# Two-layer conditioned trunk with grouped attention, convolutions and gated projections

A Trainium2 kernel in Tile, and a series of changes to it. Each change is traced through the code, then its result is given.

The kernel runs 384 tokens through two layers, keeping the residual in `xT` and feeding TensorE with high and low float32r halves in `hhi` and `hlo`, so that each projection is three products accumulated in PSUM. Shift, scale and gate vectors live in `mods[layer, part]`, 16 columns by 2 groups; they come either from `gemv_block` units, popped from `scale_q` and `shift_q` or queued in `gemv_q` for `pump`, or from `mod_vector`, which sums weighted rows on VectorE and returns a closure `done` that transposes and reduces the sum. Both routes use the single PSUM slot of tag `gv`. The tile `mix` is reused: in layer 0 its first eight chunks hold tables and scratch until `attention0` has run, and then the gated projection outputs. Dependencies follow the order in which the code accesses the same bytes, while `first` and `later` change only scheduling priority.

## The inputs

The reference program's inputs, by name, type and shape:

~~~text
x_prompt: float32 [1, 128, 2048]
x_sample: float32 [1, 256, 2048]
cache_k0: float32 [1, 128, 2, 128]
cache_v0: float32 [1, 128, 2, 128]
cache_k1: float32 [1, 128, 2, 128]
cache_v1: float32 [1, 128, 2, 128]
c: float32 [1, 2048]
c_ctx: float32 [2048]
mod_w0: float32 [2048, 6144]
mod_b0: float32 [6144]
norm_g0: float32 [2048]
w_in0: float32 [2048, 5632]
conv_w0: float32 [31, 1024]
conv_b0: float32 [1024]
ln_g0: float32 [1024]
ln_b0: float32 [1024]
q_norm_g0: float32 [128]
k_norm_g0: float32 [128]
w_out0: float32 [2048, 2048]
mod_w1: float32 [2048, 6144]
mod_b1: float32 [6144]
norm_g1: float32 [2048]
w_in1: float32 [2048, 6656]
sink1: float32 [8]
short_w1: float32 [3, 1024]
w_out1: float32 [2048, 2048]
final_norm_g: float32 [2048]
~~~

## The kernel

This version passes the check below.

~~~python
from contextlib import ExitStack, contextmanager
import numpy as np
import concourse.bass as bass
import concourse.bacc as bacc
import concourse.tile as tile
from concourse import mybir
from concourse._compat import with_exitstack
from concourse.bass_utils import run_bass_kernel_spmd
F32 = mybir.dt.float32
F32R = mybir.dt.float32r
AF = mybir.ActivationFunctionType
ALU = mybir.AluOpType
AX = mybir.AxisListType
PSUM = bass.MemoryType.PSUM
SYNC = mybir.DependencyInfo(mybir.DependencyClass.Sync, mybir.DependencyReason.DATA)
NOSYNC = mybir.DependencyInfo(mybir.DependencyClass.NoSync, mybir.DependencyReason.DATA)
P = 128
D = 2048
KC = D // P
T = 384
TS = T + 2
NT = 3
SEQ = 128
DEC = 256
HD = 128
NH = 8
NKV = 2
CW = 1024
CONF = 31
HALF = CONF // 2
PADW = HALF + SEQ + HALF + DEC + HALF
CVW = PADW - 2 * HALF
S0 = SEQ + HALF
EPS = 1e-6
LATER = 4000
NRAW = 7
NHI = 3
NLO = 3
FILL = 3
RA = 1.5
RB = 1.1
GRID_W = 64
GROUPS = ((0, 0, SEQ), (1, SEQ, T))
@with_exitstack
def trunk(ctx: ExitStack, tc: tile.TileContext, d: dict, o: dict):
    nc = tc.nc
    const = ctx.enter_context(tc.tile_pool(name="const", bufs=1))
    big = ctx.enter_context(tc.tile_pool(name="big", bufs=1))
    wp = ctx.enter_context(tc.tile_pool(name="wp", bufs=NRAW))
    tmp = ctx.enter_context(tc.tile_pool(name="tmp", bufs=2))
    small = ctx.enter_context(tc.tile_pool(name="small", bufs=2))
    ps_acc = ctx.enter_context(tc.tile_pool(name="ps_acc", bufs=5, space=PSUM))
    ps_aux = ctx.enter_context(tc.tile_pool(name="ps_aux", bufs=2, space=PSUM))
    ps_gv = ctx.enter_context(tc.tile_pool(name="ps_gv", bufs=1, space=PSUM))
    def aux(name):
        return ps_aux.tile([P, 512], F32, tag="aux", name=name)
    def acc(name):
        return ps_acc.tile([P, 512], F32, tag="acc", name=name)
    ident = const.tile([P, P], F32, name="ident")
    nc.sync.dma_start(ident, d["ident"])
    vecs = const.tile([P, NV], F32, name="vecs")
    nc.scalar.dma_start(vecs, d["vecs"])
    def vec(name):
        at, n = VECS[name]
        return vecs[:, at:at + n]
    def vcol(name, i):
        return vec(name)[:, i:i + 1]
    ones = const.tile([P, 1], F32, name="ones")
    nc.vector.memset(ones, 1.0)
    mhalf = const.tile([P, 1], F32, name="mhalf")
    nc.vector.memset(mhalf, -0.5)
    cst = const.tile([P, 2 * KC + 30], F32, name="cst")
    nc.vector.memset(cst, 0.0)
    for g, name in enumerate(("c_ctx", "c")):
        nc.scalar.activation(cst[:, g:2 * KC:2], vec(name), AF.Silu)
    def side_load(dst, src):
        ins = nc.gpsimd.dma_start(dst, src).ins
        if order["hold"] is not None:
            tc.add_manual_dep(ins, order["hold"].name, SYNC, reason="side loads wait")
    order = {"last": None, "split": None, "hold": None}
    def sync_load(dst, src):
        ins = nc.sync.dma_start(dst, src).ins
        if order["last"] is not None:
            tc.add_manual_dep(ins, order["last"].name, NOSYNC, reason="load order")
        order["last"] = ins
    def load_w(w, k0, nk, f0, nf, raw=None):
        if raw is None:
            raw = wp.tile([P, nk, nf], F32, tag="raw", name="raw")
        sync_load(raw, w[:, k0:k0 + nk, f0:f0 + nf])
        return raw
    base = tc.cur_priority
    mods = {}
    ring = {"slots": [], "n": 0}
    def ring_slot():
        if not ring["slots"]:
            return None
        ring["n"] += 1
        return ring["slots"][ring["n"] % len(ring["slots"])]
    def gemv_block(w, f0, nf, stat, done):
        nk = 2048 // nf
        st = {}
        def unit(u):
            if u == 0:
                st["ps"] = ps_gv.tile([P, 512], F32, tag="gv", name="gv")
            ps = st["ps"]
            slot = ring_slot()
            if slot is not None:
                raws = [load_w(w, nk * u, nk, f0, nf, slot.rearrange("p (k f) -> p k f", f=nf))]
            else:
                raws = [load_w(w, nk * u + nk // 2 * i, nk // 2, f0, nf) for i in range(2)]
            for i in range(nk):
                g = i % 4
                k = nk * u + i
                raw = raws[i * len(raws) // nk]
                nc.tensor.matmul(ps[32 * g:32 * g + 32, :nf], lhsT=stat(k), rhs=raw[:, i % raw.shape[1], :],
                                 start=(k < 4), stop=(k >= KC - 4))
            if nk * (u + 1) == KC:
                gs = tmp.tile([P, 512], F32, tag="gs", name="gs", bufs=1)
                nc.scalar.copy(gs[:, :nf], ps[:, :nf])
                done(gs, ps)
        return [lambda u=u: unit(u) for u in range(KC // nk)]
    def mod_tile(layer, part):
        m = const.tile([P, KC, 2], F32, name=f"mod{layer}{part}")
        mods[layer, part] = m
        return m
    def mod_finish(layer, part, sl, parts):
        n = sl.stop - sl.start
        b = vec(f"mod_b{layer}")[:, 16 * part:16 * part + 16]
        gn = vec(f"norm_g{layer}")
        dst = mods[layer, part][:, sl, :]
        if parts is not None:
            nc.vector.tensor_reduce(dst, parts, AX.X, ALU.add)
        bb = b[:, sl].unsqueeze(2).broadcast_to([P, n, 2])
        nc.vector.tensor_tensor(dst, dst, bb, ALU.add)
        if part == 1:
            gg = gn[:, sl].unsqueeze(2).broadcast_to([P, n, 2])
            nc.vector.scalar_tensor_tensor(dst, dst, 1.0, gg, ALU.add, ALU.mult)
    def mod_part(layer, part, widths=(512, 512, 512, 512), f0=0):
        if (layer, part) not in mods:
            mod_tile(layer, part)
        def consume(f0, nf, gs, pc):
            n = nf // P
            for i in range(n):
                nc.tensor.transpose(pc[:, i * P:(i + 1) * P], gs[:, i * P:(i + 1) * P], ident)
            sl = slice(f0 // P, (f0 + nf) // P)
            mod_finish(layer, part, sl, pc[:, :nf].rearrange("p (k g r) -> p k r g", g=4, r=32)[:, :, 0:2, :])
        units = []
        for nf in widths:
            units += gemv_block(d[f"mod_w{layer}"][4 * part + f0 // 512], f0 % 512, nf, lambda k: cst[:, 2 * k:2 * k + 32],
                                lambda gs, ps, f0=f0, nf=nf: consume(f0, nf, gs, ps))
            f0 += nf
        return units
    def mod_vector(layer, part, j, av, ring):
        if (layer, part) not in mods:
            mod_tile(layer, part)
        w = d[f"mod_w{layer}"][4 * part + j]
        av = av.rearrange("p (g f) -> p g f", g=2)
        with later(LATER):
            for u in range(8):
                raw = ring[u % len(ring)].rearrange("p (k f) -> p k f", k=2)
                side_load(raw, w[:, 2 * u:2 * u + 2, :])
                for i in range(2):
                    k = 2 * u + i
                    for g in range(2):
                        if k == 0:
                            nc.vector.tensor_scalar(av[:, g], raw[:, i], cst[:, 2 * k + g:2 * k + g + 1], None, ALU.mult)
                        else:
                            nc.vector.scalar_tensor_tensor(av[:, g], raw[:, i], cst[:, 2 * k + g:2 * k + g + 1], av[:, g],
                                                           ALU.mult, ALU.add)
        def done():
            sl = slice(4 * j, 4 * j + 4)
            for g in range(2):
                pc = ps_gv.tile([P, 512], F32, tag="gv", name="gvt")
                for i in range(4):
                    nc.tensor.transpose(pc[:, i * P:(i + 1) * P], av[:, g, i * P:(i + 1) * P], ident)
                nc.vector.tensor_reduce(mods[layer, part][:, sl, g:g + 1], pc.rearrange("p (k c) -> p k c", k=4),
                                        AX.X, ALU.add)
            mod_finish(layer, part, sl, None)
        return done
    def pow_half(dst):
        nc.gpsimd.tensor_tensor(dst, dst, mhalf.broadcast_to([P, dst.shape[1]]), ALU.pow)
    def rstd_cols(parts, mean, name):
        ps = aux(name)
        for n, av in enumerate(parts):
            for t in range(NT):
                nc.tensor.matmul(ps[:, t:t + 1], lhsT=av[:, t * P:(t + 1) * P], rhs=ones[:, :1],
                                 start=(n == 0 and t == 0), stop=(n == len(parts) - 1 and t == NT - 1))
        rs = const.tile([P, NT], F32, name=name)
        nc.vector.tensor_scalar(rs, ps[:, :NT], 1.0 / mean, EPS, ALU.mult, ALU.add)
        pow_half(rs)
        return rs
    def by_token(rs, name):
        pb = aux(name)
        dgs = tmp.tile([P, T], F32, tag="wk", name="diag", bufs=4)
        for t in range(NT):
            dg = dgs[:, t * P:(t + 1) * P]
            nc.vector.tensor_scalar(dg, ident, rs[:, t:t + 1], None, ALU.mult)
            nc.tensor.matmul(pb[:, t * P:(t + 1) * P], lhsT=ones.broadcast_to([P, P]), rhs=dg, start=True, stop=True)
        return pb[:, :T]
    def rstd_rows(rs, name):
        pb = by_token(rs, name)
        rb = tmp.tile([P, T], F32, tag="rb", name="rb", bufs=1)
        nc.scalar.copy(rb, pb)
        return rb
    xT = big.tile([P, KC, T], F32, tag="bigA", name="xT")
    def square_sum():
        av = tmp.tile([P, T], F32, tag="sacc", name="sacc", bufs=1)
        def each(f):
            if f == 0:
                nc.scalar.activation(av, xT[:, f, :], AF.Square)
            else:
                s = tmp.tile([P, T], F32, tag="wk", bufs=4, name="sqf")
                nc.scalar.activation(s, xT[:, f, :], AF.Square)
                nc.gpsimd.tensor_tensor(av, av, s, ALU.add)
        return av, each
    hhi = big.tile([P, KC, TS], F32R, name="hhi")
    hlo = big.tile([P, KC, TS], F32R, name="hlo")
    def split(dst_hi, dst_lo, src):
        nc.scalar.copy(dst_hi, src)
        order["split"] = nc.vector.tensor_tensor(dst_lo, src, dst_hi.bitcast(F32), ALU.subtract).ins
    def make_h(layer, k):
        for g, c0, c1 in GROUPS:
            a = mods[layer, 1][:, k, g:g + 1]
            nc.scalar.activation(hhi[:, k, c0:c1], xT[:, k, c0:c1], AF.Copy, scale=a)
            nc.vector.scalar_tensor_tensor(hlo[:, k, c0:c1], xT[:, k, c0:c1], a, hhi[:, k, c0:c1].bitcast(F32),
                                           ALU.mult, ALU.subtract)
    def make_normed(k, rb):
        h = tmp.tile([P, T], F32, tag="wk", bufs=4, name="h32")
        for g, c0, c1 in GROUPS:
            nc.vector.scalar_tensor_tensor(h[:, c0:c1], xT[:, k, c0:c1], mods[0, 1][:, k, g:g + 1], rb[:, c0:c1],
                                           ALU.mult, ALU.mult)
        split(hhi[:, k, :T], hlo[:, k, :T], h)
    gemv_q = []
    fill_q = []
    bg = {"rate": 0.0, "due": 0.0}
    def pump():
        bg["due"] += bg["rate"]
        while bg["due"] >= 1.0 - 1e-6 and gemv_q:
            bg["due"] -= 1.0
            gemv_q.pop(0)()
    @contextmanager
    def first():
        p = tc.cur_priority
        tc.cur_priority = base
        try:
            yield
        finally:
            tc.cur_priority = p + 1
    @contextmanager
    def later(n):
        p = tc.cur_priority
        tc.cur_priority = p + n
        try:
            yield
        finally:
            tc.cur_priority = p + 1
    def drain(lst):
        while lst:
            lst.pop(0)()
    def load_split(w, k0, nk, nf):
        raw = load_w(w, k0, nk, 0, nf)
        hi = wp.tile([P, nk, nf], F32R, tag="whi", name="whi", bufs=NHI)
        lo = wp.tile([P, nk, nf], F32R, tag="wlo", name="wlo", bufs=NLO)
        split(hi, lo, raw)
        return hi, lo
    def tok_unit(pp, w, u, k_first, k_last):
        for hf in range(2):
            hi, lo = load_split(w, 4 * u + 2 * hf, 2, 512)
            for i in range(2):
                k = 4 * u + 2 * hf + i
                for t in range(NT):
                    tt = slice(t * P, (t + 1) * P)
                    for n, (x, y) in enumerate(((hhi, hi), (hhi, lo), (hlo, hi))):
                        nc.tensor.matmul(pp[t], lhsT=x[:, k, tt], rhs=y[:, i, :],
                                         start=(k == k_first and n == 0), stop=(k == k_last and n == 2))
    def proj_tok(w, evac, between=None, units=(0, 1, 2, 3), before=None):
        pp = [acc(f"pt{t}") for t in range(NT)]
        for u in units:
            if before:
                before(u)
            tok_unit(pp, w, u, 4 * units[0], 4 * units[-1] + 3)
            if between:
                between()
            else:
                pump()
        for t in range(NT):
            evac(t, pp[t])
    def proj_feat(w, evac, units=(0, 1), n=T):
        pp = [acc(f"pf{j}") for j in range(2)]
        for u in units:
            for hf in range(2):
                hi, lo = load_split(w, 8 * u + 4 * hf, 4, 256)
                for i in range(4):
                    k = 8 * u + 4 * hf + i
                    for j in range(2):
                        fj = slice(j * P, (j + 1) * P)
                        for m, (x, y) in enumerate(((hi, hhi), (hi, hlo), (lo, hhi))):
                            nc.tensor.matmul(pp[j][:, :n], lhsT=x[:, i, fj], rhs=y[:, k, :n],
                                             start=(k == 8 * units[0] and m == 0),
                                             stop=(k == 8 * units[-1] + 7 and m == 2))
                for _ in range(FILL):
                    if fill_q:
                        fill_q.pop(0)()
            pump()
        for j in range(2):
            evac(j, pp[j])
    rope = const.tile([P, 2, 2, HD], F32, name="rope")
    nsink = const.tile([P, NH], F32, name="nsink")
    sink = const.tile([P, NH], F32, name="sink")
    tables = {}
    def load_tables():
        side_load(rope, d["rope"])
        side_load(sink, d["sink1"].rearrange("(a f) -> a f", a=1).broadcast_to([P, NH]))
        nc.vector.tensor_scalar(nsink, sink, -1.0, None, ALU.mult)
    def gain_tables(room):
        grope = room[:, 2048:3072].rearrange("p (i s t c) -> p i s t c", i=2, s=2, t=2)
        gqk = room[:, 1792:2048].rearrange("p (i c) -> p i c", i=2)
        tables["q"] = (gqk, grope)
        for i, nm in enumerate(("q_norm_g0", "k_norm_g0")):
            side_load(gqk[:, i, :], d[nm].rearrange("(a f) -> a f", a=1).broadcast_to([P, HD]))
        for i in range(2):
            for t in range(2):
                nc.vector.tensor_tensor(grope[:, i, 0, t, :], rope[:, 0, t, :], gqk[:, i, :], ALU.mult)
                rv = rope[:, 1, t, :].rearrange("p (a b c) -> p a b c", a=2, b=2)
                gv = gqk[:, i, :].rearrange("p (a b c) -> p a b c", a=2, b=2)
                ov = grope[:, i, 1, t, :].rearrange("p (a b c) -> p a b c", a=2, b=2)
                for b in range(2):
                    nc.vector.tensor_tensor(ov[:, :, b, :], rv[:, :, b, :], gv[:, :, 1 - b, :], ALU.mult)
    def rope_apply(dst, src, nh, cos, sin, w):
        cb = cos.unsqueeze(1).broadcast_to([P, nh, HD])
        sv = src.rearrange("p h (a b c) -> p h a b c", a=2, b=2)
        wv = w.rearrange("p h (a b c) -> p h a b c", a=2, b=2)
        nv = sin.rearrange("p (a b c) -> p a b c", a=2, b=2)
        for b in range(2):
            nc.vector.tensor_tensor(wv[:, :, :, b, :], sv[:, :, :, 1 - b, :],
                                    nv[:, :, b, :].unsqueeze(1).broadcast_to([P, nh, 2, 32]), ALU.mult)
        nc.vector.tensor_tensor(dst, src, cb, ALU.mult)
        nc.vector.tensor_tensor(dst, dst, w, ALU.add)
    def qkv_state(layer):
        kT = big.tile([P, NKV, 512], F32, tag="kT", name="kT")
        v = big.tile([P, 4, NKV * HD], F32, tag="v", name="v")
        side_load(kT[:, :, P:2 * P], d[f"cache_k{layer}"])
        side_load(v[:, 1, :], d[f"cache_v{layer}"].rearrange("b s h d -> (b s) (h d)"))
        return kT, v
    def nat_tiles():
        return [big.tile([P, NH + NKV, HD], F32, tag="att", name=f"nat{t}", bufs=3) for t in range(NT)]
    KCOL = (0, 2 * P, 3 * P)
    VSLOT = (0, 2, 3)
    def qkv_tile(layer, t, kT, v, nat, mix, base):
        x = nat[t]
        scratch = mix[:, 8 - base:16 - base, :].rearrange("p c t -> p (c t)")
        sq = scratch[:, 0:1280].rearrange("p (h c) -> p h c", c=HD)
        w0 = 1792 if layer else 0
        rw = scratch[:, w0:w0 + 1280].rearrange("p (h c) -> p h c", c=HD)
        gqk, grope = tables["q"]
        if layer == 0:
            nc.scalar.activation(sq, x, AF.Square)
            ss = small.tile([P, NH + NKV], F32, tag="ss", name="ss")
            nc.vector.tensor_reduce(ss, sq, AX.X, ALU.add)
            nc.gpsimd.tensor_scalar(ss, ss, 1.0 / HD, EPS, ALU.mult, ALU.add)
            pow_half(ss)
            nc.vector.tensor_tensor(x, x, ss.unsqueeze(2).broadcast_to([P, NH + NKV, HD]), ALU.mult)
            for i, h0, h1 in ((1, NH, NH + NKV), (0, 0, NH)):
                xx = x[:, h0:h1, :]
                if t == 0:
                    nc.vector.tensor_tensor(xx, xx, gqk[:, i, :].unsqueeze(1).broadcast_to([P, h1 - h0, HD]), ALU.mult)
                else:
                    rope_apply(xx, xx, h1 - h0, grope[:, i, 0, t - 1, :], grope[:, i, 1, t - 1, :], rw[:, h0:h1, :])
        elif t > 0:
            rope_apply(x, x, NH + NKV, rope[:, 0, t - 1, :], rope[:, 1, t - 1, :], rw)
        if t == 0:
            side_load(o[f"new_k{layer}"].rearrange("b s h d -> (b s) h d"), x[:, NH:, :])
            side_load(o[f"new_v{layer}"].rearrange("b s h d -> (b s) (h d)"), v[:, 0, :])
        pk = aux("kT_ps")
        for h in range(NKV):
            nc.tensor.transpose(pk[:, h * P:(h + 1) * P], x[:, NH + h, :], ident)
        nc.scalar.copy(kT[:, :, KCOL[t]:KCOL[t] + P], pk[:, :2 * P].rearrange("p (h c) -> p h c", h=2))
        for q in range(2):
            pq = aux("qT_ps")
            for i in range(4):
                nc.tensor.transpose(pq[:, i * P:(i + 1) * P], x[:, 4 * q + i, :], ident)
            nc.scalar.activation(mix[:, base + 4 * q:base + 4 * q + 4, t * P:(t + 1) * P],
                                 pq.rearrange("p (h c) -> p h c", h=4), AF.Copy, scale=float(HD) ** -0.5)
    def attend(layer, t, kv, kT, v, mix, base):
        nk = 1 if t == 0 else 3
        c0 = 0 if t == 0 else P
        slots = (0,) if t == 0 else (1, 2, 3)
        h0 = base + 4 * kv
        nm = small.tile([P, 4], F32, tag="nm", name="nm")
        den = small.tile([P, 4], F32, tag="den", name="den")
        pr = big.tile([P, 4, 3 * P], F32, tag="att", name="pr", bufs=3)
        for h in range(4):
            ps = aux("s_ps")[:, :nk * P]
            nc.tensor.matmul(ps, lhsT=mix[:, h0 + h, t * P:(t + 1) * P], rhs=kT[:, kv, c0:c0 + nk * P],
                             start=True, stop=True)
            if layer == 1 and t > 0:
                sl = slice(2 * P, 3 * P) if t == 1 else slice(P, 2 * P)
                nc.vector.tensor_tensor(ps[:, sl], ps[:, sl], tables["tri"][:, t - 1, :], ALU.add)
            nc.vector.tensor_reduce(nm[:, h:h + 1], ps, AX.X, ALU.max, negate=True)
            if layer == 1:
                nc.vector.tensor_tensor(nm[:, h:h + 1], nm[:, h:h + 1], nsink[:, 4 * kv + h:4 * kv + h + 1], ALU.min)
            nc.scalar.activation(pr[:, h, :nk * P], ps, AF.Exp, bias=nm[:, h:h + 1], accum_out=den[:, h:h + 1])
        if layer == 1:
            se = small.tile([P, 4], F32, tag="se", name="se")
            nc.vector.tensor_tensor(se, nm, sink[:, 4 * kv:4 * kv + 4], ALU.add)
            nc.scalar.activation(se, se, AF.Exp)
            nc.vector.tensor_tensor(den, den, se, ALU.add)
        nc.vector.reciprocal(den, den)
        for h in range(4):
            nc.scalar.activation(pr[:, h, :nk * P], pr[:, h, :nk * P], AF.Copy, scale=den[:, h:h + 1])
        pT = big.tile([P, 3, 512], F32, tag="att", name="pT", bufs=3)
        for j in range(nk):
            pp = aux("pT_ps")
            for h in range(4):
                nc.tensor.transpose(pp[:, h * P:(h + 1) * P], pr[:, h, j * P:(j + 1) * P], ident)
            nc.scalar.copy(pT[:, j, :], pp)
        po = aux("o_ps")
        for j in range(nk):
            nc.tensor.matmul(po, lhsT=v[:, slots[j], kv * HD:(kv + 1) * HD], rhs=pT[:, j, :],
                             start=(j == 0), stop=(j == nk - 1))
        nc.scalar.copy(mix[:, h0:h0 + 4, t * P:(t + 1) * P], po.rearrange("p (h c) -> p h c", h=4))
    def qkv_evacs(v, nat, rs=None):
        def put(dst, ps, t):
            if rs is None:
                nc.scalar.copy(dst, ps)
            else:
                nc.scalar.activation(dst, ps, AF.Copy, scale=rs[:, t:t + 1])
        def ev_q(q):
            return lambda t, ps: put(nat[t][:, 4 * q:4 * q + 4, :], ps.rearrange("p (h c) -> p h c", h=4), t)
        def ev_kv(t, ps):
            put(nat[t][:, NH:, :], ps[:, :256].rearrange("p (h c) -> p h c", h=2), t)
            put(v[:, VSLOT[t], :], ps[:, 256:], t)
        return ev_q(0), ev_q(1), ev_kv
    def shift_bias(ps):
        b = small.tile([P, 2], F32, tag="sb", name="sb", bufs=4)
        nc.scalar.copy(b, ps[:, T:TS])
        return b
    def biased(out, ps, func, b):
        for g, c0, c1 in GROUPS:
            nc.scalar.activation(out[:, c0:c1], ps[:, c0:c1], func, bias=b[:, g:g + 1])
    def gate_mul(mix, base, bias=False):
        def ev(c):
            def go(j, ps):
                sg = tmp.tile([P, T], F32, tag="wk", bufs=4, name="sg")
                if bias:
                    biased(sg, ps, AF.Silu, shift_bias(ps))
                else:
                    nc.scalar.activation(sg, ps[:, :T], AF.Silu)
                m = mix[:, base + c + j, :]
                nc.vector.tensor_tensor(m, m, sg, ALU.mult)
            return go
        return ev
    def out_proj(layer, w, mix, units, each=None):
        gate = mods[layer, 2]
        for u in units:
            for k in range(8 * u, 8 * u + 8):
                split(hhi[:, k, :T], hlo[:, k, :T], mix[:, k, :])
        for fb in range(8):
            def ev(j, ps, fb=fb):
                f = 2 * fb + j
                for g, c0, c1 in GROUPS:
                    nc.vector.scalar_tensor_tensor(xT[:, f, c0:c1], ps[:, c0:c1], gate[:, f, g:g + 1], xT[:, f, c0:c1],
                                                   ALU.mult, ALU.add)
                if each:
                    each(f)
            proj_feat(w[fb], ev, units)
    w0 = d["wf0"]
    ring_a = big.tile([P, 3, 2048], F32, tag="bigB", name="ring")
    ring_b = big.tile([P, 8 * PADW], F32, tag="apad", name="ring2")
    ring["slots"] = [ring_a[:, 0], ring_a[:, 1], ring_a[:, 2], ring_b[:, :2048]]
    def q_unit(k):
        hi, lo = load_split(d["wq0"][0], k, 1, 1024)
        for b in range(2):
            for t in range(NT):
                tt = slice(t * P, (t + 1) * P)
                for n, (x, y) in enumerate(((hhi, hi), (hhi, lo), (hlo, hi))):
                    nc.tensor.matmul(pq[b][t], lhsT=x[:, k, tt], rhs=y[:, 0, 512 * b:512 * b + 512],
                                     start=(k == 0 and n == 0), stop=(k == KC - 1 and n == 2))
    widths = (256, 256, 512, 512, 512)
    scale_q = mod_part(0, 1, widths)
    pq = [[acc("q0") for t in range(NT)], [acc("q1"), acc("q1"), aux("q1")]]
    av, square = square_sum()
    k0 = 0
    for j, nf in enumerate(widths):
        n = nf // P
        with first():
            sync_load(xT[:, k0:k0 + n, :], d["xT"][:, k0:k0 + n, :])
            for _ in range(2048 // (2048 // nf * P)):
                scale_q.pop(0)()
            for k in range(k0, k0 + n):
                make_h(0, k)
        last = j == len(widths) - 1
        if last:
            for k in range(k0, KC):
                square(k)
        for k in range(k0, k0 + n):
            q_unit(k)
            if not last:
                square(k)
            elif k == k0 + 1:
                rs0 = rstd_cols([av], D, "rs0")
                rb0 = rstd_rows(rs0, "rb0")
        k0 += n
    order["hold"] = order["split"]
    load_tables()
    kT, v = qkv_state(0)
    nat = nat_tiles()
    eq0, eq1, ekv = qkv_evacs(v, nat, rs0)
    for t in range(NT):
        eq0(t, pq[0][t])
        eq1(t, pq[1][t])
    cw = const.tile([P, 8, 34], F32, name="cw")
    side_load(cw, d["cw"])
    order["hold"] = None
    shift_q = mod_part(0, 0)
    lead = [6, 5, 5, 0]
    def some_shifts():
        with first():
            for _ in range(lead.pop(0)):
                shift_q.pop(0)()
    proj_tok(d["wkv0"][0], ekv, between=some_shifts)
    ring["slots"] = []
    for k in range(KC):
        make_normed(k, rb0)
    mix = big.tile([P, KC, T], F32, tag="bigB", name="mix0")
    split(hhi[:, :, T:], hlo[:, :, T:], mods[0, 0])
    spare = mix[:, :8, :].rearrange("p c t -> p (c t)")
    gain_tables(spare)
    selb = spare[:, :256].rearrange("p (g c) -> p g c", g=2)
    side_load(selb, d["selb"])
    sst = spare[:, 1280:1792].rearrange("p (k c) -> p k c", c=32)
    nc.gpsimd.memset(sst, 0.0)
    nc.gpsimd.tensor_copy(sst[:, :, 0:2], mods[0, 0])
    def add_bias(b, gs, pb):
        for g, ts in ((0, (0,)), (1, (1, 2))):
            nc.tensor.matmul(pb, lhsT=selb[:, g, :], rhs=gs, start=True, stop=True)
            for t in ts:
                if b < 2:
                    x = nat[t][:, 4 * b:4 * b + 4, :]
                    nc.vector.tensor_tensor(x, x, pb.rearrange("p (h c) -> p h c", h=4), ALU.add)
                else:
                    x = nat[t][:, NH:, :]
                    nc.vector.tensor_tensor(x, x, pb[:, :256].rearrange("p (h c) -> p h c", h=2), ALU.add)
                    x = v[:, VSLOT[t], :]
                    nc.vector.tensor_tensor(x, x, pb[:, 256:], ALU.add)
    bias_q = [f for b in range(3) for f in
              gemv_block(d["wkv0" if b == 2 else "wq0"][0], 512 * (b % 2), 512, lambda k: sst[:, k, :], lambda gs, ps, b=b: add_bias(b, gs, ps))]
    apad = big.tile([P, 8, PADW], F32, tag="apad", name="apad")
    nc.gpsimd.memset(apad, 0.0)
    def attention0():
        for t in range(NT):
            qkv_tile(0, t, kT, v, nat, mix, 8)
        for t in range(NT):
            for kv in range(NKV):
                attend(0, t, kv, kT, v, mix, 8)
    def conv_steps(c):
        st = {}
        def tap(j):
            if j == 0:
                st["o"] = tmp.tile([P, CVW], F32, tag="cv", name="cv", bufs=2)
                nc.vector.tensor_scalar(st["o"], apad[:, c, 0:CVW], cw[:, c, 0:1], vcol("conv_b0", c), ALU.mult, ALU.add)
            else:
                nc.vector.scalar_tensor_tensor(st["o"], apad[:, c, j:j + CVW], cw[:, c, j:j + 1], st["o"], ALU.mult, ALU.add)
        def done():
            nc.scalar.copy(apad[:, c, 0:SEQ], st["o"][:, 0:SEQ])
            nc.scalar.copy(apad[:, c, SEQ:T], st["o"][:, S0:S0 + DEC])
        return [lambda j=j: tap(j) for j in range(CONF)] + [done]
    bg["rate"] = 2.0
    gemv_q.extend(bias_q + mod_part(0, 2) + mod_part(1, 1) + mod_part(1, 0, (512,)))
    for fb in range(4):
        sgs = []
        def ev_gb(j, ps, sgs=sgs):
            sg = tmp.tile([P, T], F32, tag="wk", bufs=4, name="sgb")
            biased(sg, ps, AF.Sigmoid, shift_bias(ps))
            sgs.append(sg)
        def ev_ga(j, ps, sgs=sgs, fb=fb):
            c = 2 * fb + j
            b = shift_bias(ps)
            for g, c0, c1 in GROUPS:
                p0 = HALF if g == 0 else HALF + S0
                nc.vector.scalar_tensor_tensor(apad[:, c, p0:p0 + c1 - c0], ps[:, c0:c1], b[:, g:g + 1], sgs[j][:, c0:c1],
                                               ALU.add, ALU.mult)
            with later(LATER):
                for f in conv_steps(c):
                    f()
        proj_feat(w0[4 + fb], ev_gb, n=TS)
        proj_feat(w0[fb], ev_ga, n=TS)
        if fb == 1:
            attention0()
            bg["rate"] = RA
    def area(tag, n):
        return big.tile([P, {"apad": 8 * PADW, "att": 1280}.get(tag, 1024)], F32, tag=tag, name="area", bufs=n)
    ln = {}
    vring = [area("att", 3)[:, :1024] for _ in range(2)]
    sums = [area(tag, n) for tag, n in (("kT", 1), ("v", 1), ("att", 3))]
    shifts = [mod_vector(1, 0, j, sums[j - 1][:, :1024], vring) for j in (1, 2, 3)]
    def ln_mean():
        av = tmp.tile([P, T], F32, tag="sacc", name="lsum", bufs=1)
        nc.gpsimd.tensor_tensor(av, apad[:, 0, :T], apad[:, 1, :T], ALU.add)
        for c in range(2, 8):
            nc.gpsimd.tensor_tensor(av, av, apad[:, c, :T], ALU.add)
        pm = aux("mean")
        nc.tensor.matmul(pm[:, :T], lhsT=ones.broadcast_to([P, P]), rhs=av, start=True, stop=True)
        ln["m"] = tmp.tile([P, T], F32, tag="rb", name="mean", bufs=1)
        nc.scalar.activation(ln["m"], pm[:, :T], AF.Copy, scale=1.0 / CW)
    def ln_center(c):
        nc.vector.tensor_tensor(apad[:, c, :T], apad[:, c, :T], ln["m"], ALU.subtract)
        if c == 0:
            ln["v"] = tmp.tile([P, T], F32, tag="sacc", name="lvar", bufs=1)
            nc.scalar.activation(ln["v"], apad[:, c, :T], AF.Square)
        else:
            s = tmp.tile([P, T], F32, tag="wk", bufs=4, name="sql")
            nc.scalar.activation(s, apad[:, c, :T], AF.Square)
            nc.gpsimd.tensor_tensor(ln["v"], ln["v"], s, ALU.add)
    def ln_out(c):
        nc.vector.tensor_tensor(apad[:, c, :T], apad[:, c, :T], ln["r"], ALU.mult)
        nc.scalar.activation(apad[:, c, :T], apad[:, c, :T], AF.Silu, scale=vcol("ln_g0", c), bias=vcol("ln_b0", c))
    bg["rate"] = RB
    ln_mean()
    for c in range(8):
        ln_center(c)
    ln["r"] = rstd_rows(rstd_cols([ln["v"]], CW, "rsl"), "rbl")
    for c in range(8):
        ln_out(c)
    for fb in range(4):
        def ev_a(j, ps, fb=fb):
            biased(mix[:, 2 * fb + j, :], ps, AF.Silu, shift_bias(ps))
        proj_feat(w0[8 + fb], ev_a, n=TS)
    evb = gate_mul(mix, 8, bias=True)
    for fb in range(4):
        proj_feat(w0[12 + fb], evb(2 * fb), (1, 0), TS)
    for c in range(8):
        nc.vector.tensor_tensor(mix[:, c, :], mix[:, c, :], apad[:, c, :T], ALU.mult)
    out_proj(0, d["w_out0"], mix, (1,))
    av, square = square_sum()
    def each(f):
        square(f)
        if f in (3, 5, 7) and shifts:
            shifts.pop(0)()
        if f >= 8:
            make_h(1, f)
    out_proj(0, d["w_out0"], mix, (0,), each)
    drain(gemv_q)
    for k in range(8):
        make_h(1, k)
    split(hhi[:, :, T:], hlo[:, :, T:], mods[1, 0])
    rb1 = rstd_rows(rstd_cols([av], D, "rs1"), "rb1")
    mix = big.tile([P, KC, T], F32, tag="bigB", name="mix1")
    w1 = d["wf1"]
    kT, v = qkv_state(1)
    epad = big.tile([P, 8, PADW], F32, tag="apad", name="epad")
    nc.gpsimd.memset(epad, 0.0)
    def short_conv(c):
        e = epad[:, c, :]
        b = HALF - 1
        cv = tmp.tile([P, CVW], F32, tag="cv", name="cv1", bufs=2)
        nc.vector.tensor_scalar(cv, e[:, b:b + CVW], cw[:, c, 31:32], None, ALU.mult)
        nc.vector.scalar_tensor_tensor(cv, e[:, b + 1:b + 1 + CVW], cw[:, c, 32:33], cv, ALU.mult, ALU.add)
        for g, c0, c1 in GROUPS:
            f0 = 0 if g == 0 else S0
            nc.vector.scalar_tensor_tensor(mix[:, 8 + c, c0:c1], e[:, b + 2 + f0:b + 2 + f0 + c1 - c0], cw[:, c, 33:34],
                                           cv[:, f0:f0 + c1 - c0], ALU.mult, ALU.add)
    def scale_x(dst, k):
        for g, c0, c1 in GROUPS:
            ins = nc.vector.scalar_tensor_tensor(dst[:, c0:c1], xT[:, k, c0:c1], mods[1, 1][:, k, g:g + 1], rb1[:, c0:c1],
                                                 ALU.mult, ALU.mult).ins
            tc.add_manual_dep(ins, order["split"].name, NOSYNC, reason="weights first")
    def shift_split(src, k):
        for g, c0, c1 in GROUPS:
            s = mods[1, 0][:, k, g:g + 1]
            nc.scalar.activation(hhi[:, k, c0:c1], src[:, c0:c1], AF.Identity, bias=s)
            nc.vector.scalar_tensor_tensor(hlo[:, k, c0:c1], src[:, c0:c1], s, hhi[:, k, c0:c1].bitcast(F32),
                                           ALU.add, ALU.subtract)
    def conv_pair(fb, free):
        dcs = []
        def ev_dc(j, ps):
            s = tmp.tile([P, T], F32, tag="wk", bufs=4, name="dcs")
            if free:
                b = shift_bias(ps)
                nc.vector.tensor_tensor(s, ps[:, :T], rb1, ALU.mult)
                biased(s, s, AF.Identity, b)
            else:
                nc.scalar.copy(s, ps[:, :T])
            dcs.append(s)
        def ev_dx(j, ps):
            c = 2 * fb + j
            if free:
                b = shift_bias(ps)
                x = tmp.tile([P, T], F32, tag="wk", bufs=4, name="dxs")
                nc.vector.tensor_tensor(x, ps[:, :T], rb1, ALU.mult)
            for g, c0, c1 in GROUPS:
                p0 = HALF if g == 0 else HALF + S0
                e = epad[:, c, p0:p0 + c1 - c0]
                if free:
                    nc.vector.scalar_tensor_tensor(e, x[:, c0:c1], b[:, g:g + 1], dcs[j][:, c0:c1], ALU.add, ALU.mult)
                else:
                    nc.vector.tensor_tensor(e, ps[:, c0:c1], dcs[j][:, c0:c1], ALU.mult)
            short_conv(c)
        kw = dict(units=(1, 0), n=TS) if free else {}
        proj_feat(w1[8 + fb], ev_dc, **kw)
        proj_feat(w1[12 + fb], ev_dx, **kw)
    spare = [big.tile([P, 2, T], F32, tag="att", name="spare", bufs=3) for _ in range(2)]
    order1 = (*range(8, KC), *range(8))
    scaled = {k: spare[k // 2 - 4][:, k % 2, :] if 8 <= k < 12 else mix[:, k, :] for k in order1}
    conv_pair(0, True)
    fill_q.extend((lambda k=k: scale_x(scaled[k], k)) for k in order1)
    conv_pair(1, True)
    nat = nat_tiles()
    eq0, eq1, ekv = qkv_evacs(v, nat)
    late = (2, 3, 0, 1)
    proj_tok(d["wt1"][0], eq0, units=late,
             before=lambda u: [shift_split(scaled[k], k) for k in range(4 * u, 4 * u + 4)])
    proj_tok(d["wt1"][1], eq1, units=late)
    proj_tok(d["wt1"][2], ekv, units=late)
    tri = mix[:, 8:16, :].rearrange("p c t -> p (c t)")[:, 1536:1792].rearrange("p (t c) -> p t c", t=2)
    side_load(tri, d["tri"])
    tables["tri"] = tri
    for t in range(NT):
        qkv_tile(1, t, kT, v, nat, mix, 0)
    for t in range(NT):
        for kv in range(NKV):
            attend(1, t, kv, kT, v, mix, 0)
    for fb in range(2, 4):
        conv_pair(fb, False)
    vring = [area(tag, n)[:, :1024] for tag, n in (("att", 3), ("apad", 1))]
    sums = [area(tag, n) for tag, n in (("kT", 1), ("v", 1), ("att", 3), ("att", 3))]
    gates = [mod_vector(1, 2, j, sums[j][:, :1024], vring) for j in range(4)]
    def ev_db(c):
        def go(j, ps):
            m = mix[:, 8 + c + j, :]
            nc.vector.tensor_tensor(m, ps[:, :T], m, ALU.mult)
        return go
    for fb in range(4):
        proj_feat(w1[4 + fb], ev_db(2 * fb))
    evd = gate_mul(mix, 8)
    for fb in range(4):
        proj_feat(w1[16 + fb], evd(2 * fb))
    for done in gates:
        done()
    evc = gate_mul(mix, 0)
    for fb in range(4):
        proj_feat(w1[fb], evc(2 * fb), (1, 0))
    y = []
    av, square = square_sum()
    tail = []
    def y_block(q, t, new=aux):
        py = new("y_ps")
        for i in range(4):
            nc.tensor.transpose(py[:, i * P:(i + 1) * P], xT[:, 4 * q + i, t * P:(t + 1) * P], ident)
        return py
    def each(f):
        if not y:
            y.append(big.tile([P, NT, D], F32, tag="bigB", name="y"))
        if f < KC - 2:
            square(f)
        else:
            tail.append(tmp.tile([P, T], F32, tag="wk", bufs=4, name="sqf"))
            nc.scalar.activation(tail[-1], xT[:, f, :], AF.Square)
        nc.vector.tensor_scalar(xT[:, f, :], xT[:, f, :], vcol("final_norm_g", f), None, ALU.mult)
        if f % 4 == 1 and f > 4:
            q = f // 4 - 1
            nc.scalar.copy(y[0][:, 0, 512 * q:512 * q + 512], y_block(q, 0))
    out_proj(1, d["w_out1"], mix, (1, 0), each)
    mid = [y_block(q, 1, acc) for q in range(3)]
    rs2 = rstd_cols([av, *tail], D, "rs2")
    y = y[0]
    def finish(t, c0, c1, src, act):
        dst = o["y_prompt"][0] if t == 0 else o["y_sample"][0, (t - 1) * P:t * P, :]
        if act:
            nc.scalar.activation(y[:, t, c0:c1], src, AF.Copy, scale=rs2[:, t:t + 1])
        else:
            nc.vector.tensor_scalar(y[:, t, c0:c1], src, rs2[:, t:t + 1], None, ALU.mult)
        nc.sync.dma_start(dst[:, c0:c1], y[:, t, c0:c1])
    finish(0, 0, 512, y[:, 0, 0:512], False)
    finish(0, 512, 1536, y[:, 0, 512:1536], False)
    finish(0, 1536, D, y_block(3, 0), True)
    for t in range(1, NT):
        for q in range(4):
            py = mid[q] if t == 1 and q < 3 else y_block(q, t, acc if q % 2 else aux)
            finish(t, 512 * q, 512 * q + 512, py, q % 2 == 0)
_VECS = (("c_ctx", 16), ("c", 16), ("norm_g0", 16), ("mod_b0", 48), ("norm_g1", 16), ("mod_b1", 48),
         ("conv_b0", 8), ("ln_g0", 8), ("ln_b0", 8), ("final_norm_g", 16))
VECS, NV = {}, 0
for _name, _n in _VECS:
    VECS[_name] = (NV, _n)
    NV += _n
_AS_IS = ("cache_v0", "cache_v1", "q_norm_g0", "k_norm_g0", "sink1")
_OUTS = [("y_prompt", (1, SEQ, D)), ("y_sample", (1, DEC, D)),
         ("new_k0", (1, SEQ, NKV, HD)), ("new_v0", (1, SEQ, NKV, HD)),
         ("new_k1", (1, SEQ, NKV, HD)), ("new_v1", (1, SEQ, NKV, HD))]
def _by_rows(a):
    return a.reshape(a.shape[0], -1, P).transpose(2, 1, 0)
def _blocks(w, width):
    return w.reshape(KC, P, -1, width).transpose(2, 1, 0, 3)
def _layout(inputs):
    a = {name: np.asarray(x) for name, x in inputs.items()}
    out = {name: a[name] for name in _AS_IS}
    out["vecs"] = np.concatenate([a[name].reshape(n, P).T for name, n in _VECS], axis=1)
    out["xT"] = _by_rows(np.concatenate([a["x_prompt"][0], a["x_sample"][0]]))
    out["cw"] = _by_rows(np.concatenate([a["conv_w0"], a["short_w1"]]))
    for l in range(2):
        out[f"cache_k{l}"] = a[f"cache_k{l}"][0].transpose(2, 1, 0)
        out[f"mod_w{l}"] = _blocks(a[f"mod_w{l}"], 512)
        out[f"w_out{l}"] = _blocks(a[f"w_out{l}"], 256)
    w = a["w_in0"]
    out["wf0"] = _blocks(np.concatenate([w[:, :3 * CW], w[:, 3 * CW + 1536:]], axis=1), 256)
    out["wq0"] = _blocks(w[:, 3 * CW:3 * CW + 1024], 1024)
    out["wkv0"] = _blocks(w[:, 3 * CW + 1024:3 * CW + 1536], 512)
    out["wt1"] = _blocks(a["w_in1"][:, :1536], 512)
    out["wf1"] = _blocks(a["w_in1"][:, 1536:], 256)
    return out
def _tables():
    f = np.float32
    half = HD // 2
    inv = (f(10000.0) ** (-np.arange(0, half, 2, dtype=f) / f(half))).astype(f)
    tok = np.arange(DEC)
    ar = (tok // GRID_W).astype(f)[:, None] * inv
    ac = (tok % GRID_W).astype(f)[:, None] * inv
    ang = np.concatenate([ar, ar, ac, ac], axis=-1).astype(f)
    sign = np.concatenate([-np.ones(32), np.ones(32), -np.ones(32), np.ones(32)]).astype(f)
    cos, sin = np.cos(ang).astype(f), (np.sin(ang) * sign).astype(f)
    rope = np.stack([cos.reshape(2, P, HD), sin.reshape(2, P, HD)]).transpose(2, 0, 1, 3)
    i, j = np.arange(P)[:, None], np.arange(P)[None, :]
    tri = np.stack([np.where(j <= i, 0.0, -1e30), np.where(j >= i, 0.0, -1e30)], axis=1).astype(f)
    sel = np.zeros((P, 2), f)
    for g in range(4):
        sel[32 * g, 0] = 1.0
        sel[32 * g + 1, 1] = 1.0
    selb = np.repeat(sel[:, :, None], P, axis=2)
    return {"selb": np.ascontiguousarray(selb), "ident": np.eye(P, dtype=f), "rope": np.ascontiguousarray(rope), "tri": np.ascontiguousarray(tri)}
def kernel(**inputs):
    nc = bacc.Bacc("TRN2", target_bir_lowering=False, num_devices=1)
    arrays, d, o = {}, {}, {}
    for name, a in {**_layout(inputs), **_tables()}.items():
        arrays[f"in_{name}"] = np.ascontiguousarray(a)
    for name, a in arrays.items():
        d[name[3:]] = nc.dram_tensor(name, a.shape, mybir.dt.from_np(a.dtype), kind="ExternalInput").ap()
    for name, shape in _OUTS:
        o[name] = nc.dram_tensor(f"out_{name}", shape, F32, kind="ExternalOutput").ap()
    with tile.TileContext(nc, schedule_with_timeline_sim=True) as tc:
        trunk(tc, d, o)
    r = run_bass_kernel_spmd(nc, [arrays], core_ids=[0])
    return tuple(r.results[0][f"out_{name}"] for name, _ in _OUTS)
~~~

## The check

Each version is built for the chip and then run in the instruction-level simulator with its race detector on. The run must end, and the outputs must be finite and agree with the reference within bounds. A version can fail by a data race (a PSUM bank conflict among them), a semaphore race, a deadlock, NaN or inf, wrong values, a read of memory that it has not written, or a refusal by the build. The simulator fills memory that was never written with NaN and refuses most reads of bytes that still belong to an earlier tile. Tile gives a tile its slot at its first write; tiles of one tag take their slots in the order in which the code first writes them, while other ready work may be reordered; a deadlock over slots is found when the kernel is built.

## Change 1, to the kernel above

~~~diff
--- before.py
+++ after.py
@@ -37,7 +37,7 @@
 NHI = 3
 NLO = 3
 FILL = 3
-RA = 1.5
+RA = 1.35
 RB = 1.1
 GRID_W = 64
 GROUPS = ((0, 0, SEQ), (1, SEQ, T))
@@ -484,9 +484,9 @@
     for j, nf in enumerate(widths):
         n = nf // P
         with first():
-            sync_load(xT[:, k0:k0 + n, :], d["xT"][:, k0:k0 + n, :])
             for _ in range(2048 // (2048 // nf * P)):
                 scale_q.pop(0)()
+            sync_load(xT[:, k0:k0 + n, :], d["xT"][:, k0:k0 + n, :])
             for k in range(k0, k0 + n):
                 make_h(0, k)
         last = j == len(widths) - 1
@@ -558,7 +558,7 @@
         def tap(j):
             if j == 0:
                 st["o"] = tmp.tile([P, CVW], F32, tag="cv", name="cv", bufs=2)
-                nc.vector.tensor_scalar(st["o"], apad[:, c, 0:CVW], cw[:, c, 0:1], vcol("conv_b0", c), ALU.mult, ALU.add)
+                nc.scalar.activation(st["o"], apad[:, c, 0:CVW], AF.Identity, scale=cw[:, c, 0:1], bias=vcol("conv_b0", c))
             else:
                 nc.vector.scalar_tensor_tensor(st["o"], apad[:, c, j:j + CVW], cw[:, c, j:j + 1], st["o"], ALU.mult, ALU.add)
         def done():
@@ -566,7 +566,7 @@
             nc.scalar.copy(apad[:, c, SEQ:T], st["o"][:, S0:S0 + DEC])
         return [lambda j=j: tap(j) for j in range(CONF)] + [done]
     bg["rate"] = 2.0
-    gemv_q.extend(bias_q + mod_part(0, 2) + mod_part(1, 1) + mod_part(1, 0, (512,)))
+    gemv_q.extend(bias_q + mod_part(0, 2) + mod_part(1, 1))
     for fb in range(4):
         sgs = []
         def ev_gb(j, ps, sgs=sgs):
@@ -588,12 +588,14 @@
         if fb == 1:
             attention0()
             bg["rate"] = RA
+            room = mix[:, :8, :].rearrange("p c t -> p (c t)")
+            shifts = [mod_vector(1, 0, 0, room[:, 2048:], [room[:, :1024], room[:, 1024:2048]])]
     def area(tag, n):
         return big.tile([P, {"apad": 8 * PADW, "att": 1280}.get(tag, 1024)], F32, tag=tag, name="area", bufs=n)
     ln = {}
     vring = [area("att", 3)[:, :1024] for _ in range(2)]
     sums = [area(tag, n) for tag, n in (("kT", 1), ("v", 1), ("att", 3))]
-    shifts = [mod_vector(1, 0, j, sums[j - 1][:, :1024], vring) for j in (1, 2, 3)]
+    shifts += [mod_vector(1, 0, j, sums[j - 1][:, :1024], vring) for j in (1, 2, 3)]
     def ln_mean():
         av = tmp.tile([P, T], F32, tag="sacc", name="lsum", bufs=1)
         nc.gpsimd.tensor_tensor(av, apad[:, 0, :T], apad[:, 1, :T], ALU.add)
@@ -624,6 +626,8 @@
         ln_out(c)
     for fb in range(4):
         def ev_a(j, ps, fb=fb):
+            if fb == 0 and j == 0:
+                shifts.pop(0)()
             biased(mix[:, 2 * fb + j, :], ps, AF.Silu, shift_bias(ps))
         proj_feat(w0[8 + fb], ev_a, n=TS)
     evb = gate_mul(mix, 8, bias=True)
~~~

The change moves the first quarter of `mods[1, 0]` from `gemv_q` to a `mod_vector` sum in `room`, finished in the first `ev_a`, puts the first convolution tap on ScalarE, reorders the `xT` loads and lowers `RA`. Two things are to be checked: whether every reader of `selb`, `sst` and `tables["q"]` precedes the writes to `room`, and whether `gvt` can obtain the single `gv` slot where `ev_a` calls `done`.

`bias_q` holds 12 units, and only they read `selb` and `sst`. At rate 2.0 the four `proj_feat` calls of `fb` 0 and 1 pump eight times and pop 16 units, so all 12 precede `attention0()`. That call holds every use of `tables["q"]`; layer 1 unpacks the tables without reading them. `mod_vector` comes next in the code, and `later(LATER)` changes priority only, so its writes to `room` are ordered behind those reads.

Eight pumps at 1.35 pop 10 units and two at 1.1 pop 3, which makes 29. Unit 29 opens the first `mod_part(1, 1)` block, so the `gv` slot is held when `done` is called. Units 30 and 31 are pumped under `w0[9]` and unit 32 under `w0[10]`. None reads `gvt` or `mods[1, 0]`, so the block ends and frees the slot.

Unit 33 takes the slot after both `gvt` tiles. The first write to `mix` that waits for the `gvt` transposes is `mix[:, 5, :]`, elements 1920 to 2303 of `room`, evacuated after unit 32. No circle closes. Pops at `f` 3, 5 and 7 fill the other twelve columns. The ScalarE tap forms the same product plus bias, and each `xT` load still precedes its `make_h`.

Verdict: it passes the check.

Result: the version passed the check.

## Change 2, on top of change 1

~~~diff
--- before.py
+++ after.py
@@ -595,7 +595,7 @@
     ln = {}
     vring = [area("att", 3)[:, :1024] for _ in range(2)]
     sums = [area(tag, n) for tag, n in (("kT", 1), ("v", 1), ("att", 3))]
-    shifts += [mod_vector(1, 0, j, sums[j - 1][:, :1024], vring) for j in (1, 2, 3)]
+    shifts = [mod_vector(1, 0, j, sums[j - 1][:, :1024], vring) for j in (1, 2, 3)]
     def ln_mean():
         av = tmp.tile([P, T], F32, tag="sacc", name="lsum", bufs=1)
         nc.gpsimd.tensor_tensor(av, apad[:, 0, :T], apad[:, 1, :T], ALU.add)
~~~

The change assigns the list of three `mod_vector` closures to `shifts` where it was previously appended to the list already holding the closure for block 0. Two things are to be checked: whether the closure that `ev_a` pops reads a complete `sums` tile and can obtain the `gv` slot, and whether all sixteen columns of `mods[1, 0]` are written before `make_h` and `split` for layer 1 use that layer's modulation.

`ev_a` now pops the closure for `j` = 1, whose sum is `sums[0]`. Its `mod_vector` call runs eight loads of two rows, so all sixteen products per group precede the transposes that read them. At that pop 16 + 10 + 3 = 29 `gemv_q` units are issued, and unit 29 holds the `gv` slot. Units 30 to 32 need nothing from `gvt`, so the block ends and the slot is freed. This place holds.

The remaining closures, `j` = 2 and 3, are popped at `f` 3 and 5; at `f` 7 the list is empty and the guard skips the pop. The three `done` calls write columns 4 to 15 of `mods[1, 0]`. Columns 0 to 3 belong to block 0: its products are still summed in `room[:, 2048:]`, but the assignment drops the only reference to its `done`, and `gemv_q` holds no `mod_part(1, 0, ...)`.

Of the `mods` tiles, `make_h` in layer 1 reads only `mods[1, 1]`. `split(hhi[:, :, T:], hlo[:, :, T:], mods[1, 0])` then copies all sixteen columns, and four of them were never written.

Verdict: it reads memory that it has not written, or goes out of bounds.

Result: the version read memory that it had not written, or went out of bounds.

~~~text
RuntimeError: Attempt to read data for sbuf tensor mod10_2375 (id: 274) accessed memory that's partially uninitialized
~~~

## Change 3, to the kernel above

~~~diff
--- before.py
+++ after.py
@@ -566,7 +566,7 @@
             nc.scalar.copy(apad[:, c, SEQ:T], st["o"][:, S0:S0 + DEC])
         return [lambda j=j: tap(j) for j in range(CONF)] + [done]
     bg["rate"] = 2.0
-    gemv_q.extend(bias_q + mod_part(0, 2) + mod_part(1, 1) + mod_part(1, 0, (512,)))
+    gemv_q.extend(bias_q + mod_part(0, 2) + mod_part(1, 1))
     for fb in range(4):
         sgs = []
         def ev_gb(j, ps, sgs=sgs):
~~~

The change removes the 512-wide `mod_part(1, 0, (512,))` block from the work queued in `gemv_q`. Two things are to be checked: whether every column of `mods[1, 0]` is written before `split(hhi[:, :, T:], hlo[:, :, T:], mods[1, 0])` reads it, and whether the shorter `gemv_q` leaves the `gv` slot obtainable for each `gvt` tile that `shifts` requests.

`mods[1, 0]` is a `[P, KC, 2]` tile of sixteen columns. With the queued block gone, its only writers are the closures from `for j in (1, 2, 3)`. Each `done` covers `sl = slice(4 * j, 4 * j + 4)`, so they write columns 4 to 7, 8 to 11 and 12 to 15. `mod_finish` adds bias inside the same slice. No line left in the code writes columns 0 to 3. `split(hhi[:, :, T:], hlo[:, :, T:], mods[1, 0])` begins with `nc.scalar.copy(dst_hi, src)` over the whole tile, so it reads eight values per partition that nobody produced. Those values are the layer 1 shift for four of the sixteen chunks.

The queue now holds 12 + 16 + 16 = 44 units. Rate 2.0 pops 16 and eight pumps at 1.5 pop 12. The fifteenth of the sixteen pumps at 1.1 pops the last of the other 16, during the `evb` loop. The `gv` slot is therefore not held by an unfinished block at `f` 3, 5 and 7, and each `gvt` obtains it. The failure is the missing quarter alone.

Verdict: it reads memory that it has not written, or goes out of bounds.

Result: the version read memory that it had not written, or went out of bounds.

~~~text
RuntimeError: Attempt to read data for sbuf tensor mod10_3163 (id: 370) accessed memory that's partially uninitialized
~~~

## Change 4, to the kernel above

~~~diff
--- before.py
+++ after.py
@@ -354,12 +354,13 @@
         rw = scratch[:, w0:w0 + 1280].rearrange("p (h c) -> p h c", c=HD)
         gqk, grope = tables["q"]
         if layer == 0:
-            nc.scalar.activation(sq, x, AF.Square)
             ss = small.tile([P, NH + NKV], F32, tag="ss", name="ss")
-            nc.vector.tensor_reduce(ss, sq, AX.X, ALU.add)
+            for h in range(NH + NKV):
+                nc.scalar.activation(sq[:, h, :], x[:, h, :], AF.Square, accum_out=ss[:, h:h + 1])
             nc.gpsimd.tensor_scalar(ss, ss, 1.0 / HD, EPS, ALU.mult, ALU.add)
             pow_half(ss)
-            nc.vector.tensor_tensor(x, x, ss.unsqueeze(2).broadcast_to([P, NH + NKV, HD]), ALU.mult)
+            for h in range(NH + NKV):
+                nc.scalar.activation(x[:, h, :], x[:, h, :], AF.Copy, scale=ss[:, h:h + 1])
             for i, h0, h1 in ((1, NH, NH + NKV), (0, 0, NH)):
                 xx = x[:, h0:h1, :]
                 if t == 0:
~~~

The change computes the layer 0 query and key norms in `qkv_tile` with one ScalarE Square and `accum_out` per head, and applies them with one ScalarE Copy per head. Two things are to be checked: whether each of the ten `ss` columns holds only its own head's sum before GpSimd reads `ss`, and whether the in-place scalings of `x` use `ss` after `pow_half` and precede the gain and rope reads.

Ten Square activations each read `x[:, h, :]`, 128 elements, and name their own column `ss[:, h:h + 1]` as `accum_out`. The Trainium skill's page on ScalarE activation tables says that the accumulator output adds the fp32 results along the free dimension. `attend` already relies on one such sum per instruction, with a separate `den` column for each head. The ten columns together fill `ss`, and `nc.gpsimd.tensor_scalar(ss, ss, 1.0 / HD, EPS, ...)` reads the whole tile, so it depends on all ten writes.

`pow_half(ss)` rewrites `ss` in place, and each Copy takes `scale=ss[:, h:h + 1]` after it in the code, so the read follows the final value. A Copy multiplies head `h` of `x` by one factor per partition and writes back the same elements, which is the product the broadcast multiply formed. The `gqk` multiply and `rope_apply` read `x` after these writes.

`sq` is now only written. `rw` shares its elements 0 to 1279, and the overlapping accesses keep code order, so no rope value is replaced by a square.

Verdict: it passes the check.

Result: the version passed the check.

## Change 5, on top of change 1

~~~diff
--- before.py
+++ after.py
@@ -354,12 +354,13 @@
         rw = scratch[:, w0:w0 + 1280].rearrange("p (h c) -> p h c", c=HD)
         gqk, grope = tables["q"]
         if layer == 0:
-            nc.scalar.activation(sq, x, AF.Square)
             ss = small.tile([P, NH + NKV], F32, tag="ss", name="ss")
-            nc.vector.tensor_reduce(ss, sq, AX.X, ALU.add)
+            for h in range(NH + NKV):
+                nc.scalar.activation(sq[:, h, :], x[:, h, :], AF.Square, accum_out=ss[:, h:h + 1])
             nc.gpsimd.tensor_scalar(ss, ss, 1.0 / HD, EPS, ALU.mult, ALU.add)
             pow_half(ss)
-            nc.vector.tensor_tensor(x, x, ss.unsqueeze(2).broadcast_to([P, NH + NKV, HD]), ALU.mult)
+            for h in range(NH + NKV):
+                nc.scalar.activation(x[:, h, :], x[:, h, :], AF.Copy, scale=ss[:, h:h + 1])
             for i, h0, h1 in ((1, NH, NH + NKV), (0, 0, NH)):
                 xx = x[:, h0:h1, :]
                 if t == 0:
~~~

The change replaces the whole-tile square, reduction and multiply in layer 0 of `qkv_tile` with per-head ScalarE activations using `accum_out` and `scale`. Two things are to be checked: whether each `ss` column holds its own head's sum before GpSimd reads it and is final before it scales `x`, and whether the `sq` and `rw` accesses in `mix` are ordered before `mod_vector` writes the same bytes through `room`.

Each Square covers the 128 elements of one head and writes one column of the ten-column `ss`. `nc.gpsimd.tensor_scalar` reads all ten columns, so it follows every Square. `pow_half(ss)` follows on the same bytes, and each Copy reads `ss[:, h:h + 1]` after that. All ten Copies write `x` before the gain multiply or `rope_apply` reads it, so every head is scaled by its own finished factor.

`sq` and `rw` both lie in elements 0 to 1279 of `mix[:, :8, :]`. The ring slots of `room` are elements 0 to 1023 and 1024 to 2047, so both meet those bytes; the sum at 2048 to 3071 covers `grope`. Every access to `sq`, `rw`, `gqk` and `grope` in this tile comes from `gain_tables` or from the three `qkv_tile` calls in `attention0()`, and both stand before this `mod_vector` call in the code.

`sq` no longer has a reader, but its ScalarE writes still precede the ring loads as write after write. The VectorE reads of `rw` and `grope` precede as write after read. `later(LATER)` lowers priority and removes neither edge.

Verdict: it passes the check.

Result: the version passed the check.

## Change 6, on top of change 5

~~~diff
--- before.py
+++ after.py
@@ -627,8 +627,6 @@
         ln_out(c)
     for fb in range(4):
         def ev_a(j, ps, fb=fb):
-            if fb == 0 and j == 0:
-                shifts.pop(0)()
             biased(mix[:, 2 * fb + j, :], ps, AF.Silu, shift_bias(ps))
         proj_feat(w0[8 + fb], ev_a, n=TS)
     evb = gate_mul(mix, 8, bias=True)
@@ -640,7 +638,7 @@
     av, square = square_sum()
     def each(f):
         square(f)
-        if f in (3, 5, 7) and shifts:
+        if f in (1, 3, 5, 7) and shifts:
             shifts.pop(0)()
         if f >= 8:
             make_h(1, f)
~~~

The change removes the `shifts` pop from the first `ev_a` and adds a pop at `f == 1` in `each`, so all four closures run in the last layer 0 output projection. Two things are to be checked: whether the four pops complete `mods[1, 0]` before `split` reads it, and whether `room[:, 2048:]` holds the `mod_vector` sum when its `done` transposes it.

`shifts` holds four closures, for blocks 0 to 3, and `each` pops them at `f` 1, 3, 5 and 7. Their slices cover columns 0 to 15 of `mods[1, 0]`, all ahead of `split` in the code. The 44 units of `gemv_q` are gone by the last `evb` pump, since 16 + 10.8 + 17.6 exceeds 44, so no open block holds the `gv` slot. `mods[1, 0]` is fully written.

Block 0's sum lies in `room[:, 2048:]`. A chunk of `mix` is 384 elements, so this is `mix[:, 5, 128:]` and the whole of `mix[:, 6, :]` and `mix[:, 7, :]`. `ev_a` writes those chunks at `fb` 2 and 3 with `biased(mix[:, 2 * fb + j, :], ps, AF.Silu, shift_bias(ps))`, and the loop over `apad` then multiplies them. Only after that does `done` at `f` 1 transpose the bytes.

All of this is one tile and the accesses keep code order, so no race arises and no unwritten byte is read. Columns 0 to 3 become partition sums of gated activations plus bias, and layer 1 uses them as shifts for its keys, values and both `y` outputs.

Verdict: it gives wrong values.

Result: the version gave wrong values.

~~~text
output 0 (1, 128, 2048): relative error 1.416e+00 (under 2e-2 is asked for); farthest at (0, 42, 688): 55.754425048828125 for -71.8398666381836
output 1 (1, 256, 2048): relative error 1.416e+00 (under 2e-2 is asked for); farthest at (0, 250, 1867): 51.797210693359375 for -68.44670104980469
output 2 (1, 128, 2, 128): relative error 5.339e-07 (under 2e-2 is asked for); farthest at (0, 13, 1, 21): -11.028167724609375 for -11.028177261352539
output 3 (1, 128, 2, 128): relative error 5.250e-07 (under 2e-2 is asked for); farthest at (0, 104, 0, 31): -6.477777004241943 for -6.477768898010254
output 4 (1, 128, 2, 128): relative error 7.921e+01 (under 2e-2 is asked for); farthest at (0, 110, 1, 28): -914.9143676757812 for -0.8482769727706909
[cut]
~~~
